# Transformer block: mLSTM, differential attention, retention, gated feed-forward

A Trainium2 kernel in Tile, and a series of changes to it. Each change is traced through the code, then its result is given.

The kernel normalizes and transposes the input, projects it with a seven-product block multiplication (`Unit`, `Seven`), runs three sequence branches, merges them, and ends with a gated feed-forward part. Most matrix products go through `mm3`, which takes each operand as a high and a low part and adds three matmuls in one PSUM bank. Dense work is the generator `dense`, and `weave` takes a number of its steps for each weight that a branch core yields. Tiles come from tagged slots: 32 of tag "T", 4 of "ws", 5 each of "wh" and "wl", and 4 PSUM banks each for "d" and "m". Semaphores are generated from the access history in code order, so a read is ordered behind a write only if the code emits the write first.

## The inputs

The reference program's inputs, by name, type and shape:

~~~text
x: float32 [1, 1024, 1024]
norm_gains: float32 [1, 4, 1024]
w_in: float32 [1, 1024, 14344]
mlstm_conv: float32 [1, 4, 2048]
mlstm_gate_bias: float32 [1, 2, 4]
diff_lambda: float32 [1, 4, 64]
diff_subln: float32 [1, 128]
w_mlstm_out: float32 [1, 1024, 1024]
w_diff_out: float32 [1, 1024, 1024]
w_ret_out: float32 [1, 1024, 1024]
w_out: float32 [1, 1024, 1024]
w_ffn_in: float32 [1, 1024, 5632]
w_ffn_out: float32 [1, 2816, 1024]
~~~

## The kernel

This version passes the check below. Parts that the changes do not touch are left out, as marked.

~~~python
import math
from contextlib import ExitStack
import concourse.bass as bass
import concourse.tile as tile
from concourse import mybir
from concourse._compat import with_exitstack
F32 = mybir.dt.float32
F32R = mybir.dt.float32r
BF16 = mybir.dt.bfloat16
AF = mybir.ActivationFunctionType
ALU = mybir.AluOpType
AX = mybir.AxisListType
P = 128
D = 1024
S = 1024
NT = S // P
KT = D // P
HALF = 512
EPS = 1e-6
MH = 4
HD = 256
DH = 8
FF = 2816
FB = FF // P
NEG = -1e30
C_MQ, C_MK, C_MV, C_MO = 0, 1024, 2048, 3072
C_IF = 4096
C_DQ, C_DK, C_DV = 4104, 5128, 6152
C_RQ, C_RK, C_RV, C_RG = 7176, 8200, 9224, 10248
C_G = 11272
N_T, N_WS, N_W, N_D, N_H = 32, 4, 5, 4, 14
@with_exitstack
def trunk(ctx: ExitStack, tc: tile.TileContext, x, norm_gains, w_in, mlstm_conv, mlstm_gate_bias,
# ... lines 34 to 39 left out
    const = ctx.enter_context(tc.tile_pool(name="const", bufs=1))
    pool = ctx.enter_context(tc.tile_pool(name="pool", bufs=2))
    dram = ctx.enter_context(tc.tile_pool(name="dram", bufs=1, space=bass.MemoryType.DRAM))
    psp = ctx.enter_context(tc.tile_pool(name="psp", bufs=8, space=bass.MemoryType.PSUM))
    counter = [0]
    def nm(s):
        counter[0] += 1
        return f"{s}_{counter[0]}"
    def big(shape, dtype=F32, name="t"):
        return pool.tile(shape, dtype, tag="T", bufs=N_T, name=nm(name))
    def small(shape, tag, dtype=F32, bufs=2):
        return pool.tile(shape, dtype, tag=tag, bufs=bufs, name=nm(tag))
    def psum(dense=False):
        return psp.tile([P, HALF], F32, tag="d" if dense else "m", bufs=N_D if dense else 8 - N_D, name=nm("ps"))
    ident = const.tile([P, P], F32, name="ident")
    tri = const.tile([P, P], F32, name="tri")
    retc = const.tile([P, 3 * MH], F32, name="retc")
    gbias = const.tile([P, 2 * MH], F32, name="gbias")
    expo = const.tile([P, 8], F32, name="expo")
    nc.gpsimd.memset(expo, -0.5)
    def gain(i):
        g = big([P, D], name=f"gain{i}")
        nc.scalar.dma_start(g, norm_gains[0, i:i + 1, :].broadcast_to([P, D]))
        return g
    b_dram = [dram.tile([D, S], F32, name=f"branch{i}") for i in range(3)]
    g_dram = [dram.tile([D, S], F32, name=f"gate{i}") for i in range(3)]
    y_dram = dram.tile([D, S], F32, name="y_dram")
    m_dram = dram.tile([MH, P, 8, S], F32, name="m_dram")
    r_dram = dram.tile([MH, P, 8, S], F32, name="r_dram")
    qk_dram = dram.tile([DH, 2, 2, P, S], F32, name="qk_dram")
    dv_dram = dram.tile([S, D], F32, name="dv_dram")
    x2_dram = dram.tile([S, D], F32, name="x2_dram")
    rows_dram = dram.tile([2, MH, S], F32, name="rows_dram")
    def halfs(sh):
        return slice(sh * HALF, (sh + 1) * HALF)
    def half_tile(shape=(P, HALF), dtype=F32):
        return pool.tile(list(shape), dtype, tag="s2k", bufs=N_H, name=nm("s2k"))
    def parts_tile(shape):
        return tuple(pool.tile(list(shape), F32R, tag=t, bufs=N_W, name=nm(t)) for t in ("wh", "wl"))
    def split_sbuf(hi, lo, src):
        nc.scalar.copy(hi, src)
        nc.vector.tensor_sub(lo, src, hi.bitcast(F32))
    def mm3(ps, lhs, rhs, start, stop, more=False):
        (lh, ll), (rh, rl) = lhs, rhs
        nc.tensor.matmul(ps, lh, rh, start=start, stop=False, skip_group_check=more)
        nc.tensor.matmul(ps, lh, rl, start=False, stop=False, skip_group_check=more)
        nc.tensor.matmul(ps, ll, rh, start=False, stop=stop, skip_group_check=more)
    class Act:
        def __init__(self, name):
            self.hi = [[None] * (KT // 2) for _ in range(2)]
            self.lo = [[None] * (KT // 2) for _ in range(2)]
            self.name = name
        def slot(self, sh, kt):
            kp = kt // 2
            if self.hi[sh][kp] is None:
                self.hi[sh][kp] = big([P, 2, HALF], F32R, self.name + "h")
                self.lo[sh][kp] = big([P, 2, HALF], F32R, self.name + "l")
            return self.hi[sh][kp][:, kt % 2, :], self.lo[sh][kp][:, kt % 2, :]
        def tile(self, kt, st):
            h, l = self.slot(st // 4, kt)
            c = slice((st % 4) * P, (st % 4 + 1) * P)
            return h[:, c], l[:, c]
    class Block:
        def __init__(self, specs, run, own=False):
            self.specs, self.run, self.own = specs, run, own
            self.stage = self.w = None
        def load(self):
            if self.stage is None:
                self.stage = []
                for src, shape in self.specs:
                    t = big(shape, F32, "ws") if self.own else pool.tile(shape, F32, tag="ws", bufs=N_WS, name=nm("ws"))
                    nc.sync.dma_start(t, src)
                    self.stage.append(t)
        def split(self):
            self.load()
            if self.w is None:
                self.w = []
                for t, (_, (p, nk, n)) in zip(self.stage, self.specs):
                    if self.own:
                        hi, lo = big([p, nk, n], F32R, "wh"), big([p, nk, n], F32R, "wl")
                        split_sbuf(hi, lo, t)
                        self.w.append([(hi[:, k, :], lo[:, k, :]) for k in range(nk)])
                        continue
                    steps = []
                    for k in range(0, nk, nk // 2):
                        hi, lo = parts_tile([p, nk // 2, n])
                        split_sbuf(hi, lo, t[:, k:k + nk // 2, :])
                        steps += [(hi[:, i, :], lo[:, i, :]) for i in range(nk // 2)]
                    self.w.append(steps)
                self.stage = ()
    def stream(blocks):
        for i, b in enumerate(blocks):
# ... lines 132 to 135 left out
            if after and i == 0:
                after[0].load()
            first = True
            for _ in b.run(b.w):
                if first:
                    if after:
                        after[0].split()
                    if len(after) > 1:
                        after[1].load()
                    first = False
                yield
            b.w = ()
            if i + 1 < len(blocks) and callable(blocks[i + 1]):
                blocks[i + 1]()
    def cols_of(w, c, n=P, k0=0, nk=KT):
        return w[k0 * P:(k0 + nk) * P, c:c + n].rearrange("(k p) c -> p k c", p=P), [P, nk, n]
    def proj_half(act, w, sh, evac):
        ps = psum(True)
        for kt in range(KT):
            mm3(ps, w[kt], act.slot(sh, kt), kt == 0, kt == KT - 1)
            if kt == 3:
                yield
        evac(ps, sh)
        yield
    def rsqrt(dst, ss, scale, tag):
        t = small([P, 1], tag + "v", bufs=4)
        nc.vector.tensor_scalar(t, ss, scale, EPS, op0=ALU.mult, op1=ALU.add)
        nc.gpsimd.tensor_tensor(dst, t, expo[:, 0:1], op=ALU.pow)
    def square_sum(src, n, tag):
        junk = small([P, n], "junk", BF16 if n > HALF else F32, bufs=1)
        ss = small([P, 1], tag + "s", bufs=4)
        nc.scalar.activation(junk, src, AF.Square, accum_out=ss)
        return ss
    def norm_factor(src):
        ss = square_sum(src, D, "x")
        rstd = small([P, 1], "xr", bufs=4)
        rsqrt(rstd, ss, 1.0 / D, "x")
        return rstd
    ROLES = ("A11", "A12", "A22", "S1", "S2", "S3", "S4")
    class Seven:
        def __init__(self):
            self.parts = {}
        def slot(self, role, q):
            if (role, q // 2) not in self.parts:
                self.parts[role, q // 2] = big([P, 2, HALF], F32R, role + "h"), big([P, 2, HALF], F32R, role + "l")
            return tuple(t[:, q % 2, :] for t in self.parts[role, q // 2])
        def put(self, role, i, src):
            self.slot(role, 2 * i)
            split_sbuf(*self.parts[role, i], src)
        def drop(self, role):
            for i in range(2):
                self.parts.pop((role, i))
    def turned(src, sh, g, seven, xs):
        for kt in range(KT) if sh == 0 else (4, 5, 0, 1, 6, 7, 2, 3):
            ps = psum()
            for i in range(4):
                nc.tensor.transpose(ps[:, i * P:(i + 1) * P], src[i][:, kt * P:(kt + 1) * P], ident)
            col = pcol[:, g + kt:g + kt + 1]
            role, q = "A" + str(sh + 1) + str(kt // 4 + 1), kt % 4
            if (role, q // 2) not in xs:
                xs[role, q // 2] = big([P, 2, HALF], name="hx")
            x = xs[role, q // 2][:, q % 2, :]
            if role == "A21":
                nc.scalar.activation(x, ps, AF.Copy, scale=col)
            else:
                h, l = seven.slot(role, q)
                nc.scalar.activation(h, ps, AF.Copy, scale=col)
                if kt % 2:
                    nc.vector.scalar_tensor_tensor(l, ps, col, h.bitcast(F32), op0=ALU.mult, op1=ALU.subtract)
                    nc.scalar.activation(x, ps, AF.Copy, scale=col)
                else:
                    nc.vector.tensor_scalar(x, ps, col, None, op0=ALU.mult)
                    nc.vector.tensor_sub(l, x, h.bitcast(F32))
            yield
    def left_sums(seven, xs):
        for role, dst, op, x, y in (("S1", "A22", ALU.add, "A21", "A22"), ("S2", "A22", ALU.subtract, "A22", "A11"),
                                    ("S3", "A21", ALU.subtract, "A11", "A21"), ("S4", "A12", ALU.subtract, "A12", "A22")):
            for i in range(2):
                nc.vector.tensor_tensor(xs[dst, i], xs[x, i], xs[y, i], op=op)
            for i in range(2):
                seven.put(role, i, xs[dst, i])
            yield
        xs.clear()
    LO, HI = slice(0, 4), slice(4, 8)
    class Unit:
        def __init__(self, seven, w, cols, evac, own=False):
            self.seven, self.src, self.cols, self.evac, self.own = seven, w, cols, evac, own
            self.w, self.raw, self.eng = {}, [None, None], nc.vector
        def load(self, u):
            self.raw[u] = big([P, KT, P], name="ws") if self.own else pool.tile([P, KT, P], F32, tag="ws", bufs=N_WS, name=nm("ws"))
            nc.sync.dma_start(self.raw[u], cols_of(self.src, self.cols[u])[0])
        def split(self, *roles):
            (b11, b21), (b12, b22) = ((t[:, LO, :], t[:, HI, :]) for t in self.raw)
            sub = {"T1": (b12, b12, b11), "T2": (b12, b22, b12), "T3": (b11, b12, b11), "T4": (b12, b21, b12)}
            for r in roles:
                if r in sub:
                    src = sub[r][0]
                    self.eng.tensor_tensor(*sub[r], op=ALU.subtract)
                else:
                    src = {"B11": b11, "B21": b21, "B22": b22}[r]
                self.w[r] = parts_tile([P, 4, P])
                split_sbuf(*self.w[r], src)
        def product(self, ps, right, left, more):
            wh, wl = self.w.pop(right)
            for q in range(4):
                mm3(ps, (wh[:, q, :], wl[:, q, :]), self.seven.slot(left, q), q == 0 and not more, q == 3, more)
        def kept(self, ps):
            t = half_tile()
            nc.scalar.copy(t, ps)
            return t
        def p1(self):
            self.x = psum(True)
            self.product(self.x, "B11", "A11", False)
            self.a = self.kept(self.x)
        def p2(self, dense=True):
            z = psum(dense)
            self.product(z, "B21", "A12", False)
            self.evac(0, 0, z, self.a)
        def p6(self):
            self.product(self.x, "T2", "S2", True)
            self.b = self.kept(self.x)
        def p5(self, dense=True):
            self.y = psum(dense)
            self.product(self.y, "T1", "S1", False)
            self.e = self.kept(self.y)
        def p7(self):
            self.product(self.x, "T3", "S3", True)
            self.evac(1, 1, self.x, self.e)
        def p3(self):
            self.product(self.y, "B22", "S4", True)
            self.evac(1, 0, self.y, self.b)
        def p4(self):
            self.product(self.x, "T4", "A22", True)
            self.evac(0, 1, self.x, None)
            self.x = self.y = self.a = self.b = self.e = None
    def steady(units):
        chain = list(units) + [None]
        for i in range(2):
            chain[0].load(i)
        chain[0].split("B11", "B21", "T1", "T2")
        for u, after in zip(chain, chain[1:]):
            yield from follow(u, after)
    def follow(u, after):
# ... lines 279 to 283 left out
        yield
        if after is not None:
            after.load(0)
            after.load(1)
        u.p6()
        u.split("T4")
        yield
        u.p5()
        if after is not None:
            after.split("B11")
        yield
        u.p7()
        if after is not None:
            after.split("B21")
        yield
        u.p3()
        if after is not None:
            after.split("T1")
        yield
        u.p4()
        if after is not None:
            after.split("T2")
        yield
    def begin(units, seven, xs, turns):
        a, b, c = units
        for u in units:
            u.eng = nc.gpsimd
        a.p1()
        a.p2(False)
        b.load(0)
        b.load(1)
        b.split("B11", "B21")
        for _ in range(3):
            next(turns, None)
        b.p1()
        b.p2(False)
        for _ in range(2):
            next(turns, None)
        c.load(0)
        c.load(1)
        c.split("B11", "B21")
        for _ in range(2):
            next(turns, None)
        c.p1()
        c.p2(False)
        for _ in turns:
            pass
        sums = left_sums(seven, xs)
        for u in units:
            u.split("T1")
        next(sums)
        for u in units:
            u.p5(False)
            u.split("T2")
        next(sums)
        for u in units:
            u.p6()
            u.split("T3")
        next(sums)
        for u in units:
            u.p7()
            u.split("B22")
        next(sums)
        for u in units:
            u.p3()
            u.split("T4")
        for u in units:
            u.p4()
    def total(ps, part):
        if part is None:
            part = half_tile()
            nc.scalar.copy(part, ps)
        else:
            nc.vector.tensor_add(part, ps, part)
        return part
    def stored(dst, func=None):
        def evac(j, sh, ps, part):
            if part is None:
                part = half_tile()
                nc.scalar.activation(part, ps, func or AF.Copy)
            else:
                nc.vector.tensor_add(part, ps, part)
                if func is not None:
                    nc.scalar.activation(part, part, func)
            nc.sync.dma_start(dst(j)[:, halfs(sh)], part)
        return evac
    def convolved(dst, blk):
        raw = {}
        def conv(j, sh):
            t = raw[j, sh]
            if sh == 0:
                nc.gpsimd.memset(t[:, 0:3], 0.0)
            else:
                nc.gpsimd.tensor_copy(t[:, 0:3], raw[j, 0][:, HALF:HALF + 3])
            r = half_tile()
# ... lines 379 to 418 left out
    u_col = const.tile([P, NT, MH], F32, name="u_col")
    em_col = const.tile([P, NT, MH], F32, name="em_col")
    gc = const.tile([P, NT, 2 * MH], F32, name="gc")
    pcol = const.tile([P, 88], F32, name="pcol")
    sub_col = const.tile([P, 1], F32, name="sub_col")
    neg_lam = const.tile([P, 1], F32, name="neg_lam")
# ... lines 425 to 496 left out
        def chunks(t):
            return t.rearrange("h (c l) -> h c l", l=P)
# ... lines 499 to 524 left out
    VA = HD + 2
    def chunk_of(src, u):
        t = u["ch"] = big([P, 8, P], name="ch")
        c = u["c"]
        nc.sync.dma_start(t, src[u["hd"]][:, :, c * P:(c + 1) * P])
    def natural(ch, i):
        ps = psum()
        for j in range(2):
            nc.tensor.transpose(ps[:, j * P:(j + 1) * P], ch[:, i + j, :], ident)
        return ps[:, :HD]
    def natural_k(ch, scale):
        ps = natural(ch, 2)
        kw = half_tile([P, 2, HD], F32R)
        nc.scalar.activation(kw[:, 0, :], ps, AF.Copy, scale=scale)
        nc.vector.scalar_tensor_tensor(kw[:, 1, :], ps, scale, kw[:, 0, :].bitcast(F32), op0=ALU.mult, op1=ALU.subtract)
        return kw
# ... lines 541 to 549 left out
    def both(t):
        return t[:, 0], t[:, 1]
    def cols_at(t, a, b):
        return t[0][:, a:b], t[1][:, a:b]
# ... lines 554 to 562 left out
    def scores_t(ch):
        ps = psum()
        for j in range(2):
            nc.tensor.matmul(ps[:, :P], ch[:, 2 + j, :], ch[:, j, :], start=j == 0, stop=j == 1)
        return ps[:, :P]
    def finish_chunk(u, spill):
        ps = psum()
        for j in range(2):
            nc.tensor.transpose(ps[:, j * P:(j + 1) * P], u["hn"][:, j * P:(j + 1) * P], ident)
        t = half_tile([P, 2, P])
        nc.vector.tensor_mul(t, ps[:, :HD].rearrange("p (j l) -> p j l", j=2), u["ch"][:, 4:6, :])
        c, hd = u["c"], u["hd"]
        nc.sync.dma_start(spill[hd * HD:(hd + 1) * HD, c * P:(c + 1) * P].rearrange("(j p) s -> p j s", p=P), t)
    def split_state(d):
        d["parts"] = half_tile([P, 2, d["st"].shape[2]], F32R), half_tile([P, 2, d["st"].shape[2]], F32R)
        split_sbuf(*d["parts"], d["st"])
    ml = [{} for _ in range(MH)]
    def mlstm_core():
# ... lines 581 to 637 left out
        def end(u):
            finish_chunk(u, b_dram[0])
            if u["c"] == NT - 1:
                ml[u["hd"]].clear()
        yield from pipelined(m_dram, 0, start, middle, end)
    def pipelined(src, first, start, middle, end):
        units = [dict(hd=hd, c=c) for hd in range(MH) for c in range(NT)]
        before = None
# ... lines 646 to 660 left out
    def diff_load(hd, sh, d):
        d["q", sh] = big([P, 2, HALF], F32R, "dq")
        d["k", sh] = [big([P, 2, HALF], F32R, "dk") for _ in range(2)]
        for i in range(2):
            q, k = (qk_dram[hd, j, i][:, halfs(sh)].rearrange("(c p) s -> p c s", c=2) for j in range(2))
            for a in range(2):
                nc.sync.dma_start(d["k", sh][i][64 * a:64 * a + 64].bitcast(F32), k)
            nc.sync.dma_start(d["q", sh][64 * i:64 * i + 64].bitcast(F32), q)
    def diff_load_v(hd, d):
        d["v"] = big([P, NT, P], name="dv")
        nc.sync.dma_start(d["v"], dv_dram[:, hd * P:(hd + 1) * P].rearrange("(t p) e -> p t e", p=P))
    diff_qk = [{} for _ in range(DH)]
    def half_cols(c):
        return slice((c % 4) * P, (c % 4 + 1) * P)
    def diff_core():
        ndist = dist[0]
        def scores(u):
            hd, qb = u["hd"], u["qb"]
            d = diff_qk[hd]
            slope = 2.0 ** (-8.0 * (hd + 1) / DH)
            kend = (qb + 1) * P
            off = S - kend
            parts = [(0, min(kend, HALF))] + ([(HALF, kend)] if kend > HALF else [])
            last = len(parts) - 1
            sb = u["sb"] = [big([P, kend], name="sb") if kend > HALF else half_tile([P, kend]) for _ in range(2)]
            mx = small([P, 2, 2], "mx", bufs=4)
            sm = u["sm"] = small([P, 2], "sm", bufs=4)
            for c in range(2):
                for n, (a, b) in enumerate(parts):
                    ps = psum()
                    for i in range(2):
                        nc.tensor.matmul(ps[:, :b - a], d["q", qb // 4][:, c, half_cols(qb)], d["k", n][i][:, c, :b - a],
                                         start=i == 0, stop=i == 1)
                    nc.vector.tensor_tensor_reduce(out=sb[c][:, a:b], in0=ps[:, :b - a], in1=ndist[:, off + a:off + b], scale=1.0,
                                                   scalar=-3.0e38 if n == 0 else mx[:, c, 0:1], op0=ALU.add, op1=ALU.max,
                                                   accum_out=mx[:, c, n:n + 1])
                nmx = small([P, 1], "nmx", bufs=4)
                nc.vector.tensor_scalar(nmx, mx[:, c, last:last + 1], -slope, None, op0=ALU.mult)
                nc.scalar.activation(sb[c], sb[c], AF.Exp, bias=nmx, scale=slope, accum_out=sm[:, c:c + 1])
        def weights(u):
            sb, sm = u["sb"], u["sm"]
            u["rec"] = small([P, 2], "rec", bufs=4)
            nc.vector.reciprocal(u["rec"], sm)
            rat = small([P, 1], "rat", bufs=4)
            nc.vector.tensor_scalar(rat, u["rec"][:, 1:2], sm[:, 0:1], neg_lam, op0=ALU.mult, op1=ALU.mult)
            nc.vector.scalar_tensor_tensor(sb[0], sb[1], rat, sb[0], op0=ALU.mult, op1=ALU.add)
        def turn(u):
            qb = u["qb"]
            u["at"] = []
            for g in range((qb + 4) // 4):
                n = min(4, qb + 1 - g * 4)
                ps = psum()
                for i in range(n):
                    kb = g * 4 + i
                    nc.tensor.transpose(ps[:, i * P:(i + 1) * P], u["sb"][0][:, kb * P:(kb + 1) * P], ident)
                at = half_tile()
                (nc.scalar.copy if g == 0 else nc.vector.tensor_copy)(at[:, :n * P], ps[:, :n * P])
                u["at"].append(at)
        def values(u):
            hd, qb = u["hd"], u["qb"]
            v = diff_qk[hd]["v"]
            o_ps = psum()
            for kb in range(qb + 1):
                nc.tensor.matmul(o_ps[:, :P], u["at"][kb // 4][:, half_cols(kb)], v[:, kb, :],
                                 start=kb == 0, stop=kb == qb)
            r1 = u["rec"][:, 0:1]
            ss = square_sum(o_ps[:, :P], P, "d")
            nc.vector.tensor_scalar(ss, ss, r1, r1, op0=ALU.mult, op1=ALU.mult)
            fac = small([P, 1], "dfac", bufs=4)
            rsqrt(fac, ss, 1.0 / P, "d")
            hn = u["hn"] = small([P, HD], "hk", bufs=2)
            nc.vector.tensor_scalar(hn[:, :P], o_ps[:, :P], fac, r1, op0=ALU.mult, op1=ALU.mult)
        out = {}
        def finish(u):
            hd, qb = u["hd"], u["qb"]
            sh = qb // 4
            if qb % 4 == 3:
                out["t"] = half_tile()
            ps = psum()
            nc.tensor.transpose(ps[:, :P], u["hn"][:, :P], ident)
            nc.scalar.activation(out["t"][:, half_cols(qb)], ps[:, :P], AF.Copy, scale=sub_col)
            if qb % 4 == 0:
                nc.sync.dma_start(b_dram[1][hd * P:(hd + 1) * P, halfs(sh)], out["t"])
        units = [dict(hd=hd, qb=qb) for hd in range(DH) for qb in reversed(range(NT))]
        scores(units[0])
        yield 20
# ... lines 747 to 749 left out
        for n, u in enumerate(units):
            hd, qb = u["hd"], u["qb"]
            later = units[n + 2] if n + 2 < len(units) else None
            if hd + 1 < DH:
                if qb == 4:
                    diff_load(hd + 1, 1, diff_qk[hd + 1])
                if qb == 3:
                    diff_load(hd + 1, 0, diff_qk[hd + 1])
                    diff_load_v(hd + 1, diff_qk[hd + 1])
            turn(u)
            if later is not None:
                scores(later)
            if n > 0:
                finish(units[n - 1])
            w = qb + 3
            yield w
            if n + 1 < len(units):
                weights(units[n + 1])
            values(u)
            if qb == 0:
                diff_qk[hd].clear()
            yield w
        finish(units[-1])
    rt = [{} for _ in range(MH)]
    def ret_core():
        retm = half_tile([P, MH, P])
        nc.scalar.dma_start(retm, c_ret)
        def start(u):
            hd, c = u["hd"], u["c"]
            d = rt[hd]
            ch = u["ch"]
            s_ps = scores_t(ch)
            if c < NT - 1:
                u["kw"] = natural_k(ch, retc[:, hd:hd + 1])
            u["v"] = natural_v(ch, False)
            n = 3 * P if c > 0 else P
            w = half_tile([P, n])
            nc.vector.tensor_mul(w[:, :P], s_ps, retm[:, hd, :])
            if c > 0:
                nc.vector.tensor_copy(w[:, P:].rearrange("p (j l) -> p j l", j=2), ch[:, 0:2, :])
            u["w"] = half_tile([P, n], F32R), half_tile([P, n], F32R)
            split_sbuf(*u["w"], w)
        def middle(u):
            hd, c = u["hd"], u["c"]
            d = rt[hd]
            num = chunk_products(u, d, HD)
            ss = square_sum(num[:, :HD], HD, "r")
            t = small([P, 1], "rv1", bufs=4)
            nc.vector.tensor_scalar(t, ss, retc[:, 2 * MH + hd:2 * MH + hd + 1], EPS, op0=ALU.mult, op1=ALU.add)
            fac = small([P, 1], "rfac", bufs=4)
            nc.gpsimd.tensor_tensor(fac, t, expo[:, 0:1], op=ALU.pow)
            if c < NT - 1:
                kv = psum()
                for j in range(2):
                    mm3(kv[:, j * HD:(j + 1) * HD], cols_at(both(u["kw"]), j * P, (j + 1) * P), both(u["v"]), True, True)
                kv = kv.rearrange("p (j e) -> p j e", j=2)
                if c == 0:
                    d["st"] = small([P, 2, HD], "st", bufs=1)
                    nc.vector.tensor_copy(d["st"], kv)
                else:
                    nc.vector.scalar_tensor_tensor(d["st"], d["st"], (1.0 - 2.0 ** (-5.0 - hd)) ** P, kv, op0=ALU.mult, op1=ALU.add)
                split_state(d)
            nc.vector.tensor_mul(fac, fac, retc[:, MH + hd:MH + hd + 1])
            u["hn"] = small([P, HD], "hk", bufs=2)
            nc.scalar.activation(u["hn"], num[:, :HD], AF.Copy, scale=fac)
        def end(u):
            finish_chunk(u, b_dram[2])
            if u["c"] == NT - 1:
                rt[u["hd"]].clear()
        yield from pipelined(r_dram, 4 * MH, start, middle, end)
    bT = [Act("b") for _ in range(3)]
    yT = Act("y")
    BRANCHES = (0, 2, 1)
    def load_branch(b, sh):
        for kt in range(KT):
            t = half_tile()
            nc.sync.dma_start(t, b_dram[b][kt * P:(kt + 1) * P, halfs(sh)])
            h, l = bT[b].slot(sh, kt)
            split_sbuf(h, l, t)
            if kt % 2:
                yield
    def beside(run, side, n):
        for _ in run:
            for _ in range(n):
                next(side, None)
            yield
        for _ in side:
            pass
    def merge_blocks(n):
        b = BRANCHES[n]
        def half(o, sh, w):
            rows = slice(o * P, (o + 1) * P)
            g, y = half_tile(), None
            nc.sync.dma_start(g, g_dram[b][rows, halfs(sh)])
            if n > 0:
                y = half_tile()
                nc.sync.dma_start(y, y_dram[rows, halfs(sh)])
            def evac(ps, sh):
                nc.vector.tensor_mul(g, ps, g)
                if n > 0:
                    nc.gpsimd.tensor_tensor(g, g, y, op=ALU.add)
                if n < 2:
                    nc.sync.dma_start(y_dram[rows, halfs(sh)], g)
                else:
                    h, l = yT.slot(sh, o)
                    split_sbuf(h, l, g)
            return proj_half(bT[b], w, sh, evac)
        def two(w, o, sides):
            for sh in range(2):
                steps = (s for j in range(2) for s in half(o + j, sh, w[j]))
                yield from beside(steps, sides[sh], 1)
        def one(o):
            def run(w):
                for sh in range(2):
                    yield from half(o, sh, w[0])
            return run
        def cols(o):
            return cols_of(w_branch[b], o * P)
        nothing = iter(())
        out = [Block([cols(0), cols(1)], lambda w: two(w, 0, (load_branch(b, 1), nothing)))]
        out += [Block([cols(o)], one(o)) for o in range(2, KT - 2)]
        side = load_branch(BRANCHES[n + 1], 0) if n < 2 else nothing
        out.append(Block([cols(KT - 2), cols(KT - 1)], lambda w: two(w, KT - 2, (nothing, side))))
        return out
    z = [[None] * 4 for _ in range(2)]
    gains = {}
    def norm_steps(sh, i):
        st = sh * 4 + i
        t = z[sh][i]
        xt = big([P, D], name="xr")
        nc.sync.dma_start(xt, x[st * P:(st + 1) * P, :])
        rstd = norm_factor(t)
        yield
        nc.vector.scalar_tensor_tensor(t, t, rstd, gains[1], op0=ALU.mult, op1=ALU.mult)
        nc.vector.tensor_add(xt, xt, t)
        nc.sync.dma_start(x2_dram[st * P:(st + 1) * P, :], xt)
        rstd = norm_factor(xt)
        yield
        nc.scalar.activation(t, xt, AF.Copy, scale=rstd)
    def out_blocks():
        acc = {}
        turns = {sh: turned(z[sh], sh, 80, h2, h2x) for sh in range(2)}
        def run_of(sh, ch, kp):
            def run(w):
                if sh == 0 and ch == 0 and kp == 0:
                    gains[1] = gain(1)
                if kp == 0:
                    acc["ps"] = [psum(ch == 0) for _ in range(4)]
                for i in range(4):
                    for a in range(2):
                        kt = kp * 2 + a
                        mm3(acc["ps"][i], yT.tile(kt, sh * 4 + i), w[0][a], kt == 0, kt == KT - 1)
                    if i % 2:
                        yield
                if sh == 1 and kp == KT // 2 - 1:
                    for _ in range(2):
                        next(turns[0], None)
                if kp == KT // 2 - 1:
                    for i in range(4):
                        if ch == 0:
                            z[sh][i] = big([P, D], name="z")
                        (nc.scalar.copy if i % 2 else nc.vector.tensor_copy)(z[sh][i][:, halfs(ch)], acc["ps"][i])
                    if ch == 1:
                        steps = [norm_steps(sh, i) for i in range(4)]
                        for _ in range(3):
                            for g in steps:
                                next(g, None)
            return run
        def run_last(w):
            before = []
            ups[0].load(0)
            ups[0].load(1)
            for i in range(4):
                ps = psum(True)
                for kt in range(KT):
                    mm3(ps, yT.tile(kt, 4 + i), w[kt // 2][kt % 2], kt == 0, kt == KT - 1)
                    if kt == 3:
                        next(turns[0], None)
                        for g in before:
                            next(g, None)
                        yield
                next(turns[0], None)
                nc.scalar.copy(z[1][i][:, halfs(1)], ps)
                for g in before:
                    next(g, None)
                before = before[-1:] + [norm_steps(1, i)]
                next(before[-1])
                yield
            for _ in turns[0]:
                pass
            z[0][:] = [None] * 4
            ups[0].split("B11", "B21")
            for _ in range(2):
                for g in before:
                    next(g, None)
        out = [Block([cols_of(w_out, ch * HALF, HALF, kp * 2, 2)], run_of(sh, ch, kp))
               for sh, ch in ((0, 0), (0, 1), (1, 0)) for kp in range(KT // 2)]
        out.append(Block([cols_of(w_out, HALF, HALF, kp * 2, 2) for kp in range(KT // 2)], run_last, own=True))
        return out, turns[1]
    NP = FB // 2
    hid = {r: dram.tile([NP, P, HALF], F32, name=f"hid_{r}") for r in ROLES}
    h2 = Seven()
    h2x = {}
    def gated():
        h = {}
        def evac(j, sh, ps, part):
            if (j, sh) == (0, 1):
                part = half_tile()
                nc.scalar.activation(part, ps, AF.Silu)
            else:
                nc.vector.tensor_add(part, ps, part)
                if j == 0:
# ... lines 962 to 967 left out
        return evac, h
    def up(blk, own=False):
        evac, h = gated()
        u = Unit(h2, w_ffn_in, (blk * P, FF + blk * P), evac, own)
        u.blk, u.h = blk, h
        return u
    def keep(role, p, t):
        nc.sync.dma_start(hid[role][p], t)
    def keep_hidden(first, second):
# ... lines 977 to 1001 left out
    def down():
        f = [None] * NT
        w = []
        def load(p):
            w.append([big([P, D], name="wd") for _ in range(2)])
            for i in range(2):
                nc.sync.dma_start(w[p][i], w_ffn_out[(2 * p + i) * P:(2 * p + i + 1) * P, :])
        def right(role, p):
            b11, b12, b21, b22 = (w[p][i][:, halfs(ch)] for i in range(2) for ch in range(2))
            if role == "B11":
# ... lines 1012 to 1049 left out
        def operands():
            k = done[0]
            make(k + 1)
            load_left(k + 4)
            done[0] += 1
            o, ready[k] = ready[k], None
            return o
# ... lines 1057 to 1060 left out
        def step(ps, o, j, first, last, more):
            mm3(ps, cols_at(o[0], j * P, (j + 1) * P), o[1], first and not more, last, more)
        def product(ps, more):
            for p in range(NP):
                o = operands()
                for j in range(4):
                    step(ps[j], o, j, p == 0, p == NP - 1, more)
        def finish(st, xt, s2):
            ss = small([P, 1], "xs", bufs=4)
            nc.vector.tensor_add(ss, s2[:, 0:1], s2[:, 1:2])
            rstd = small([P, 1], "xr", bufs=4)
            rsqrt(rstd, ss, 1.0 / D, "x")
            for ch in range(2):
                cs = halfs(ch)
                nc.vector.scalar_tensor_tensor(f[st][:, cs], f[st][:, cs], rstd, gains[3][:, cs], op0=ALU.mult, op1=ALU.mult)
                nc.vector.tensor_add(xt[:, cs], xt[:, cs], f[st][:, cs])
                nc.sync.dma_start(out[st * P:(st + 1) * P, cs], xt[:, cs])
        def squares(st, ch, s2, src=None):
            junk = small([P, HALF], "junk", bufs=1)
            nc.scalar.activation(junk, f[st][:, halfs(ch)] if src is None else src, AF.Square, accum_out=s2[:, ch:ch + 1])
        def x2_of(st):
            xt = big([P, D], name="x2")
            nc.sync.dma_start(xt, x2_dram[st * P:(st + 1) * P, :])
            return xt
# ... lines 1085 to 1131 left out
    hT, hx = Seven(), {}
    def of(cols, evac, own=False):
        return Unit(hT, w_in, cols, evac, own)
    def head(dst, cols, kinds, hd):
        for i, (c, evac) in enumerate(zip(cols, kinds)):
            c += hd * HD
            yield of((c, c + P), evac(lambda j, i=i: dst[hd][:, 2 * i + j, :], hd))
# ... lines 1139 to 1160 left out
    def projections():
        n = 7 * (len(units) - 3)
        side = load_branch(BRANCHES[0], 0)
        for i, _ in enumerate(steady(units[3:])):
# ... lines 1165 to 1176 left out
            if i == n - 1:
                for r in ROLES:
                    hT.drop(r)
                merges[0].split()
            yield
    def need(n):
        while made[0] < n:
            next(dense)
    merges = [b for n in range(3) for b in merge_blocks(n)]
    more, turns = out_blocks()
    def everything():
        yield from projections()
        yield from stream(merges + more)
    dense = everything()
    nc.scalar.dma_start(ident, c_ident)
    hn = []
    def load_x(n):
        for _ in range(n):
            st = len(hn)
            xt = big([P, D], name="x")
            nc.sync.dma_start(xt, x[st * P:(st + 1) * P, :])
            hn.append(xt)
    def normed(st):
        rstd = norm_factor(hn[st])
        nc.vector.tensor_scalar(hn[st], hn[st], rstd, None, op0=ALU.mult)
    load_x(4)
    units[0].load(0)
    units[0].load(1)
    nc.scalar.activation(expo[:, 1:2], expo[:, 0:1], AF.Silu)
    prow = half_tile([P, P])
    nc.vector.memset(prow, 0.0)
    nc.scalar.dma_start(prow[0:64, :], mlstm_conv[0].rearrange("j (b p) -> (j b) p", p=P))
    nc.scalar.dma_start(prow[64:65, :], diff_subln)
    for i in (0, 2):
        nc.scalar.dma_start(prow[72 + 4 * i:80 + 4 * i, :], norm_gains[0, i, :].rearrange("(k p) -> k p", p=P))
    nc.scalar.dma_start(tri, c_tri)
    nc.scalar.dma_start(retc, c_retcol)
    nc.scalar.dma_start(gbias, mlstm_gate_bias.rearrange("o i h -> o (i h)").broadcast_to([P, 2 * MH]))
    for st in range(4):
        normed(st)
        load_x(1)
    ps = psum()
    nc.tensor.transpose(ps[:, :P], prow, ident)
    nc.vector.tensor_copy(pcol, ps[:, :88])
    nc.vector.tensor_scalar(sub_col, pcol[:, 64:65], 1.0 - lam_init, None, op0=ALU.mult)
    units[0].split("B11", "B21")
    for _ in turned(hn[:4], 0, 72, hT, hx):
        pass
    for st in range(4, NT):
        normed(st)
    begin(units[:3], hT, hx, turned(hn[4:], 1, 72, hT, hx))
    hn.clear()
    made[0] = 3
    gate_products()
    rows_steps = gate_rows()
    for i in range(14):
        next(dense)
        next(rows_steps, None)
    for _ in rows_steps:
        pass
    def weave(core, rate):
        owed = 0.0
        for w in core:
            owed += rate * w
            while owed >= 1.0:
                next(dense, None)
                owed -= 1.0
    weave(mlstm_core(), 2.6)
    weave(ret_core(), 2.6)
    need(len(units))
    weave(diff_core(), 63 / 892)
    for _ in dense:
        pass
    begin(ups[:3], h2, h2x, turns)
    z[1][:] = [None] * 4
    second = down()
    feed_forward(second)
    for _ in second:
        pass
_INS = ["x", "norm_gains", "w_in", "mlstm_conv", "mlstm_gate_bias", "diff_lambda", "diff_subln",
        "w_mlstm_out", "w_diff_out", "w_ret_out", "w_out", "w_ffn_in", "w_ffn_out"]
_OUTS = [((1, S, D), "float32")]
def _constants():
# ... lines 1260 to 1268 left out
    gl = gam[None, :] ** (i[:, None] + 1.0)
    col = np.concatenate([zeta, gl, gl * gl / HD], axis=1)
    reset = np.ones((MH, S))
    reset[:, ::P] = 0.0
    return {"c_ident": np.eye(P, dtype=f), "c_dist": dist.astype(f), "c_tri": tri.astype(f), "c_ret": ret.astype(f),
            "c_retcol": col.astype(f), "c_reset": reset.astype(f)}
def kernel(**inputs):
# ... lines 1276 to 1284 left out
    for name, a in given.items():
        a = _np.ascontiguousarray(a)
        arrays[f"in_{name}_dram"] = a
        args.append(nc.dram_tensor(f"in_{name}_dram", a.shape, _mybir.dt.from_np(a.dtype), kind="ExternalInput").ap())
    for i, (shape, dtype) in enumerate(_OUTS):
        dt = _mybir.dt.from_np(_np.dtype(dtype))
        args.append(nc.dram_tensor(f"out_{i}_dram", shape, dt, kind="ExternalOutput").ap())
# ... lines 1292 to 1297 left out
~~~

## The check

Each version is built for the chip and then run in the instruction-level simulator with its race detector on. The run must end, and the outputs must be finite and agree with the reference within bounds. A version can fail by a data race (a PSUM bank conflict among them), a semaphore race, a deadlock, NaN or inf, wrong values, a read of memory that it has not written, or a refusal by the build. The simulator fills memory that was never written with NaN and refuses most reads of bytes that still belong to an earlier tile. Tile gives a tile its slot at its first write; tiles of one tag take their slots in the order in which the code first writes them, while other ready work may be reordered; a deadlock over slots is found when the kernel is built.

## Change 1, to the kernel above

~~~diff
--- before.py
+++ after.py
@@ -185,7 +185,7 @@
         def drop(self, role):
             for i in range(2):
                 self.parts.pop((role, i))
-    def turned(src, sh, g, seven, xs):
+    def turned(src, sh, g, seven, xs, marks=None):
         for kt in range(KT) if sh == 0 else (4, 5, 0, 1, 6, 7, 2, 3):
             ps = psum()
             for i in range(4):
@@ -199,7 +199,9 @@
                 nc.scalar.activation(x, ps, AF.Copy, scale=col)
             else:
                 h, l = seven.slot(role, q)
-                nc.scalar.activation(h, ps, AF.Copy, scale=col)
+                done = nc.scalar.activation(h, ps, AF.Copy, scale=col)
+                if marks is not None:
+                    marks.append(done)
                 if kt % 2:
                     nc.vector.scalar_tensor_tensor(l, ps, col, h.bitcast(F32), op0=ALU.mult, op1=ALU.subtract)
                     nc.scalar.activation(x, ps, AF.Copy, scale=col)
@@ -220,7 +222,7 @@
     class Unit:
         def __init__(self, seven, w, cols, evac, own=False):
             self.seven, self.src, self.cols, self.evac, self.own = seven, w, cols, evac, own
-            self.w, self.raw, self.eng = {}, [None, None], nc.vector
+            self.w, self.raw = {}, [None, None]
         def load(self, u):
             self.raw[u] = big([P, KT, P], name="ws") if self.own else pool.tile([P, KT, P], F32, tag="ws", bufs=N_WS, name=nm("ws"))
             nc.sync.dma_start(self.raw[u], cols_of(self.src, self.cols[u])[0])
@@ -230,7 +232,7 @@
             for r in roles:
                 if r in sub:
                     src = sub[r][0]
-                    self.eng.tensor_tensor(*sub[r], op=ALU.subtract)
+                    nc.vector.tensor_sub(*sub[r])
                 else:
                     src = {"B11": b11, "B21": b21, "B22": b22}[r]
                 self.w[r] = parts_tile([P, 4, P])
@@ -306,21 +308,20 @@
         yield
     def begin(units, seven, xs, turns):
         a, b, c = units
-        for u in units:
-            u.eng = nc.gpsimd
+        for u in (b, c):
+            if u.raw[0] is None:
+                u.load(0)
+                u.load(1)
         a.p1()
         a.p2(False)
-        b.load(0)
-        b.load(1)
         b.split("B11", "B21")
         for _ in range(3):
             next(turns, None)
         b.p1()
         b.p2(False)
+        a.split("T1")
         for _ in range(2):
             next(turns, None)
-        c.load(0)
-        c.load(1)
         c.split("B11", "B21")
         for _ in range(2):
             next(turns, None)
@@ -329,26 +330,13 @@
         for _ in turns:
             pass
         sums = left_sums(seven, xs)
-        for u in units:
-            u.split("T1")
         next(sums)
-        for u in units:
-            u.p5(False)
-            u.split("T2")
-        next(sums)
-        for u in units:
-            u.p6()
-            u.split("T3")
-        next(sums)
-        for u in units:
-            u.p7()
-            u.split("B22")
-        next(sums)
-        for u in units:
-            u.p3()
-            u.split("T4")
-        for u in units:
-            u.p4()
+        for role, p in (("T1", "p5"), ("T2", "p6"), ("T3", "p7"), ("B22", "p3"), ("T4", "p4")):
+            for u in units:
+                if role != "T1" or u is not a:
+                    u.split(role)
+                getattr(u, p)(*([False] if p == "p5" else []))
+            next(sums, None)
     def total(ps, part):
         if part is None:
             part = half_tile()
@@ -719,7 +707,7 @@
         def values(u):
             hd, qb = u["hd"], u["qb"]
             v = diff_qk[hd]["v"]
-            o_ps = psum()
+            o_ps = psum(True)
             for kb in range(qb + 1):
                 nc.tensor.matmul(o_ps[:, :P], u["at"][kb // 4][:, half_cols(kb)], v[:, kb, :],
                                  start=kb == 0, stop=kb == qb)
~~~

The change reorders `begin` so that each unit splits a role just before its product, loads `b` and `c` earlier, moves the weight subtractions to `nc.vector`, and gives `o_ps` the tag "d". Two things are to be checked: whether the earlier loads in `begin` find slots that need no later work to free them, and whether `o_ps` and the interleaved `dense` tiles fit in the `N_D` slots.

Each `Unit` keeps two `raw` tiles until its "T4" split, which stands after `c.load(1)` in the old order too. The six tiles of `a`, `b` and `c` are live together either way, and no other "ws" stage is pending, since the last `Block` is `own`. On entry, tag "T" holds 8 tiles of A11 and A12 parts, 4 of `xs` and 4 sources. Even six `raw` tiles there make 22, and `turns` adds 8 for A21 and A22: 30 of 32. The early loads wait for nothing later. Per unit the roles still run "T1", "T2", "T3", "B22", "T4", and the loop skips the "T1" that `a` already has.

`o_ps` is written and read inside `values` with no yield between. In the merges `proj_half` leaves one "d" tile open across a yield, so two of `N_D` = 4 are used. The four of `acc["ps"]` come only after 3 × 32 merge steps, while the rate grants 63. The Trainium skill's PSUM page clears bits per 2 KiB bank, and each tile is its own bank.

Verdict: it passes the check.

Result: the version passed the check.

## Change 2, on top of change 1

~~~diff
--- before.py
+++ after.py
@@ -161,13 +161,14 @@
         t = small([P, 1], tag + "v", bufs=4)
         nc.vector.tensor_scalar(t, ss, scale, EPS, op0=ALU.mult, op1=ALU.add)
         nc.gpsimd.tensor_tensor(dst, t, expo[:, 0:1], op=ALU.pow)
-    def square_sum(src, n, tag):
-        junk = small([P, n], "junk", BF16 if n > HALF else F32, bufs=1)
+    def square_sum(src, n, tag, junk=None):
+        if junk is None:
+            junk = small([P, n], "junk", BF16 if n > HALF else F32, bufs=1)
         ss = small([P, 1], tag + "s", bufs=4)
         nc.scalar.activation(junk, src, AF.Square, accum_out=ss)
         return ss
-    def norm_factor(src):
-        ss = square_sum(src, D, "x")
+    def norm_factor(src, junk=None):
+        ss = square_sum(src, D, "x", junk)
         rstd = small([P, 1], "xr", bufs=4)
         rsqrt(rstd, ss, 1.0 / D, "x")
         return rstd
@@ -747,10 +748,10 @@
             turn(u)
             if later is not None:
                 scores(later)
+            w = qb + 3
+            yield w
             if n > 0:
                 finish(units[n - 1])
-            w = qb + 3
-            yield w
             if n + 1 < len(units):
                 weights(units[n + 1])
             values(u)
@@ -845,7 +846,7 @@
         def two(w, o, sides):
             for sh in range(2):
                 steps = (s for j in range(2) for s in half(o + j, sh, w[j]))
-                yield from beside(steps, sides[sh], 1)
+                yield from beside(steps, sides[sh], 2)
         def one(o):
             def run(w):
                 for sh in range(2):
@@ -871,7 +872,7 @@
         nc.vector.scalar_tensor_tensor(t, t, rstd, gains[1], op0=ALU.mult, op1=ALU.mult)
         nc.vector.tensor_add(xt, xt, t)
         nc.sync.dma_start(x2_dram[st * P:(st + 1) * P, :], xt)
-        rstd = norm_factor(xt)
+        rstd = norm_factor(xt, t)
         yield
         nc.scalar.activation(t, xt, AF.Copy, scale=rstd)
     def out_blocks():
@@ -904,32 +905,25 @@
                                 next(g, None)
             return run
         def run_last(w):
-            before = []
-            ups[0].load(0)
-            ups[0].load(1)
+            for u in ups[:2]:
+                u.load(0)
+                u.load(1)
             for i in range(4):
                 ps = psum(True)
                 for kt in range(KT):
                     mm3(ps, yT.tile(kt, 4 + i), w[kt // 2][kt % 2], kt == 0, kt == KT - 1)
                     if kt == 3:
                         next(turns[0], None)
-                        for g in before:
-                            next(g, None)
                         yield
+                nc.scalar.copy(z[1][i][:, halfs(1)], ps)
+                for _ in norm_steps(1, i):
+                    pass
                 next(turns[0], None)
-                nc.scalar.copy(z[1][i][:, halfs(1)], ps)
-                for g in before:
-                    next(g, None)
-                before = before[-1:] + [norm_steps(1, i)]
-                next(before[-1])
                 yield
             for _ in turns[0]:
                 pass
             z[0][:] = [None] * 4
             ups[0].split("B11", "B21")
-            for _ in range(2):
-                for g in before:
-                    next(g, None)
         out = [Block([cols_of(w_out, ch * HALF, HALF, kp * 2, 2)], run_of(sh, ch, kp))
                for sh, ch in ((0, 0), (0, 1), (1, 0)) for kp in range(KT // 2)]
         out.append(Block([cols_of(w_out, HALF, HALF, kp * 2, 2) for kp in range(KT // 2)], run_last, own=True))
@@ -1188,8 +1182,9 @@
         rstd = norm_factor(hn[st])
         nc.vector.tensor_scalar(hn[st], hn[st], rstd, None, op0=ALU.mult)
     load_x(4)
-    units[0].load(0)
-    units[0].load(1)
+    for u in units[:3]:
+        u.load(0)
+        u.load(1)
     nc.scalar.activation(expo[:, 1:2], expo[:, 0:1], AF.Silu)
     prow = half_tile([P, P])
     nc.vector.memset(prow, 0.0)
@@ -1208,10 +1203,12 @@
     nc.vector.tensor_copy(pcol, ps[:, :88])
     nc.vector.tensor_scalar(sub_col, pcol[:, 64:65], 1.0 - lam_init, None, op0=ALU.mult)
     units[0].split("B11", "B21")
-    for _ in turned(hn[:4], 0, 72, hT, hx):
+    marks = []
+    for _ in turned(hn[:4], 0, 72, hT, hx, marks):
         pass
     for st in range(4, NT):
-        normed(st)
+        with tc.issue_after(marks[st - 2].ins):
+            normed(st)
     begin(units[:3], hT, hx, turned(hn[4:], 1, 72, hT, hx))
     hn.clear()
     made[0] = 3
~~~

The change moves `finish` after the first yield in `diff_core`, doubles the side steps in `two`, reuses `t` as `junk`, loads units earlier, simplifies `run_last`, and queues `normed` behind `marks`. Two things are to be checked: whether every `load_branch` read of `b_dram[1]` follows the `finish` that writes those rows, and whether `t` holds nothing still needed when `norm_factor(xt, t)` overwrites it.

`finish` stores half 0 of rows `hd` of `b_dram[1]` at `qb` 0. For `hd` 7 that is unit 63, whose store comes from `finish(units[-1])`, behind the last yield. Each merge yields 8 + 4 × 4 + 8 = 32 dense steps. The second merge's last four, 61 to 64, carry `load_branch` of branch 1, half 0, as their side. With two side steps each, step 61 emits `kt` 0 to 3 and step 62 emits `kt` 4 to 7.

At `63 / 892`, step 62 falls due at weight 62 × 892 / 63 = 877.8 of 892, the core's whole weight by the rate's denominator (the printed yields sum to 852, and lines 747 to 749 are left out). After unit 61 only 4 + 4 + 3 + 3 = 14 remain, so its second yield, at 878, releases the step. The load of `kt` 7 is emitted before any store to half 0 of those rows, so it has no write to wait for. It reads never-written memory, which the simulator fills with NaN.

At the second place, `nc.vector.tensor_add(xt, xt, t)` reads `t` before the Square overwrites it, and the closing Copy rewrites it whole. That place holds.

Verdict: it produces NaN or inf.

Result: the version produced NaN or inf.

~~~text
NonfiniteError: branch1_73 has 65536 nan elements, 100%
~~~

## Change 3, on top of change 1

~~~diff
--- before.py
+++ after.py
@@ -161,13 +161,14 @@
         t = small([P, 1], tag + "v", bufs=4)
         nc.vector.tensor_scalar(t, ss, scale, EPS, op0=ALU.mult, op1=ALU.add)
         nc.gpsimd.tensor_tensor(dst, t, expo[:, 0:1], op=ALU.pow)
-    def square_sum(src, n, tag):
-        junk = small([P, n], "junk", BF16 if n > HALF else F32, bufs=1)
+    def square_sum(src, n, tag, junk=None):
+        if junk is None:
+            junk = small([P, n], "junk", BF16 if n > HALF else F32, bufs=1)
         ss = small([P, 1], tag + "s", bufs=4)
         nc.scalar.activation(junk, src, AF.Square, accum_out=ss)
         return ss
-    def norm_factor(src):
-        ss = square_sum(src, D, "x")
+    def norm_factor(src, junk=None):
+        ss = square_sum(src, D, "x", junk)
         rstd = small([P, 1], "xr", bufs=4)
         rsqrt(rstd, ss, 1.0 / D, "x")
         return rstd
@@ -747,10 +748,10 @@
             turn(u)
             if later is not None:
                 scores(later)
+            w = qb + 3
+            yield w
             if n > 0:
                 finish(units[n - 1])
-            w = qb + 3
-            yield w
             if n + 1 < len(units):
                 weights(units[n + 1])
             values(u)
@@ -845,7 +846,7 @@
         def two(w, o, sides):
             for sh in range(2):
                 steps = (s for j in range(2) for s in half(o + j, sh, w[j]))
-                yield from beside(steps, sides[sh], 1)
+                yield from beside(steps, sides[sh], 2)
         def one(o):
             def run(w):
                 for sh in range(2):
@@ -871,7 +872,7 @@
         nc.vector.scalar_tensor_tensor(t, t, rstd, gains[1], op0=ALU.mult, op1=ALU.mult)
         nc.vector.tensor_add(xt, xt, t)
         nc.sync.dma_start(x2_dram[st * P:(st + 1) * P, :], xt)
-        rstd = norm_factor(xt)
+        rstd = norm_factor(xt, t)
         yield
         nc.scalar.activation(t, xt, AF.Copy, scale=rstd)
     def out_blocks():
@@ -904,32 +905,25 @@
                                 next(g, None)
             return run
         def run_last(w):
-            before = []
-            ups[0].load(0)
-            ups[0].load(1)
+            for u in ups[:2]:
+                u.load(0)
+                u.load(1)
             for i in range(4):
                 ps = psum(True)
                 for kt in range(KT):
                     mm3(ps, yT.tile(kt, 4 + i), w[kt // 2][kt % 2], kt == 0, kt == KT - 1)
                     if kt == 3:
                         next(turns[0], None)
-                        for g in before:
-                            next(g, None)
                         yield
+                nc.scalar.copy(z[1][i][:, halfs(1)], ps)
+                for _ in norm_steps(1, i):
+                    pass
                 next(turns[0], None)
-                nc.scalar.copy(z[1][i][:, halfs(1)], ps)
-                for g in before:
-                    next(g, None)
-                before = before[-1:] + [norm_steps(1, i)]
-                next(before[-1])
                 yield
             for _ in turns[0]:
                 pass
             z[0][:] = [None] * 4
             ups[0].split("B11", "B21")
-            for _ in range(2):
-                for g in before:
-                    next(g, None)
         out = [Block([cols_of(w_out, ch * HALF, HALF, kp * 2, 2)], run_of(sh, ch, kp))
                for sh, ch in ((0, 0), (0, 1), (1, 0)) for kp in range(KT // 2)]
         out.append(Block([cols_of(w_out, HALF, HALF, kp * 2, 2) for kp in range(KT // 2)], run_last, own=True))
@@ -1188,8 +1182,9 @@
         rstd = norm_factor(hn[st])
         nc.vector.tensor_scalar(hn[st], hn[st], rstd, None, op0=ALU.mult)
     load_x(4)
-    units[0].load(0)
-    units[0].load(1)
+    for u in units[:3]:
+        u.load(0)
+        u.load(1)
     nc.scalar.activation(expo[:, 1:2], expo[:, 0:1], AF.Silu)
     prow = half_tile([P, P])
     nc.vector.memset(prow, 0.0)
@@ -1208,10 +1203,12 @@
     nc.vector.tensor_copy(pcol, ps[:, :88])
     nc.vector.tensor_scalar(sub_col, pcol[:, 64:65], 1.0 - lam_init, None, op0=ALU.mult)
     units[0].split("B11", "B21")
-    for _ in turned(hn[:4], 0, 72, hT, hx):
+    marks = []
+    for _ in turned(hn[:4], 0, 72, hT, hx, marks):
         pass
     for st in range(4, NT):
-        normed(st)
+        with tc.issue_after(marks[st - 2].ins):
+            normed(st)
     begin(units[:3], hT, hx, turned(hn[4:], 1, 72, hT, hx))
     hn.clear()
     made[0] = 3
@@ -1232,7 +1229,7 @@
     weave(mlstm_core(), 2.6)
     weave(ret_core(), 2.6)
     need(len(units))
-    weave(diff_core(), 63 / 892)
+    weave(diff_core(), 60 / 892)
     for _ in dense:
         pass
     begin(ups[:3], h2, h2x, turns)
~~~

The change delays `finish` in `diff_core`, runs two side steps per step in `two`, lowers the diff weave rate to `60 / 892`, passes `t` as `junk`, loads units earlier, and queues `normed` behind `marks`. Two things are to be checked: whether the earlier unit loads leave enough slots of their tags, and whether each `load_branch` read of `b_dram[1]` comes after the `finish` that stores those rows.

The six `raw` tiles of `units[:3]` live until "T4" in `begin`, after both positions of the loads, so "ws" holds the same set, and nothing else of that tag is written between. Were all six in "T", 8 `hn` tiles, 6 `raw` and 12 of the first `turned` make 26 of 32. In `run_last` the `Block` is `own`, so the four tiles of `ups[:2]` meet no pending "ws" stage. In "T" they would join 8 weight parts, 8 of `yT`, 8 `z`, 1 gain and 3 of the first turned pair: 32 of 32. Later pairs and `xt` then wait for the weight parts and `yT`; the matmuls that free these write "d" banks, copied into `z` tiles already held, so they need no new slot of "T".

Each merge yields 32 dense steps, and the side that reads half 0 of `b_dram[1]` starts at step 61. The rate `60 / 892` grants 60 steps over 892 of weight. `weave` runs its core to the end, so `finish(units[-1])` is emitted before `for _ in dense:` reaches step 61, and every load waits for its store. The moved `finish` still precedes `values(u)`, and `tensor_add` reads `t` before it serves as `junk`.

Verdict: it passes the check.

Result: the version passed the check.

## Change 4, on top of change 3

~~~diff
--- before.py
+++ after.py
@@ -331,13 +331,26 @@
         for _ in turns:
             pass
         sums = left_sums(seven, xs)
+        for u in units:
+            u.split("T1")
         next(sums)
-        for role, p in (("T1", "p5"), ("T2", "p6"), ("T3", "p7"), ("B22", "p3"), ("T4", "p4")):
-            for u in units:
-                if role != "T1" or u is not a:
-                    u.split(role)
-                getattr(u, p)(*([False] if p == "p5" else []))
-            next(sums, None)
+        for u in units:
+            u.p5(False)
+            u.split("T2")
+        next(sums)
+        for u in units:
+            u.p6()
+            u.split("T3")
+        next(sums)
+        for u in units:
+            u.p7()
+            u.split("B22")
+        next(sums)
+        for u in units:
+            u.p3()
+            u.split("T4")
+        for u in units:
+            u.p4()
     def total(ps, part):
         if part is None:
             part = half_tile()
@@ -708,7 +721,7 @@
         def values(u):
             hd, qb = u["hd"], u["qb"]
             v = diff_qk[hd]["v"]
-            o_ps = psum(True)
+            o_ps = psum()
             for kb in range(qb + 1):
                 nc.tensor.matmul(o_ps[:, :P], u["at"][kb // 4][:, half_cols(kb)], v[:, kb, :],
                                  start=kb == 0, stop=kb == qb)
~~~

The change unrolls the role loop of `begin` into separate passes over `units`, splitting each role one pass ahead of its product, and allocates `o_ps` in `values` with `psum()`. Two things are to be checked: whether the in-place subtraction for "T1" is applied exactly once to each unit's `raw`, and whether `o_ps` and the other tiles of tag "m" fit in its slots.

`begin` keeps `a.split("T1")` after `b.p2(False)`, and the new pass `for u in units:` calls `u.split("T1")` for `a`, `b` and `c`. The entry `"T1": (b12, b12, b11)` writes b12 − b11 back into `raw`. For `b` and `c` this happens once. For `a` it happens twice, leaving B12 − 2·B11, and the second pair of parts replaces the first in `self.w`. "T2" and "T3" of `a` are then off by +B11 and "T4" by −B11. With S2 = S1 − A11, block (1, 0) gains −S1·B11 + S2·B11 = −A11·B11. Block (1, 1) gains −A21·B11, while (0, 1) cancels.

`o_ps` now takes tag "m", with 4 slots. The banks of `scores`, `turn` and `finish` are read right after their writes, both readers of `o_ps` stand in `values`, and the merges keep only "d" open, so this place holds.

`begin` serves `units[:3]` and `ups[:3]`, so the second column block of `units[0]` and of `ups[0]` is finite but wrong.

Verdict: it gives wrong values.

Result: the version gave wrong values.

~~~text
output 0 (1, 1024, 1024): relative error 1.588e-01 (under 2e-2 is asked for); farthest at (0, 999, 914): 1.4415459632873535 for -0.22709524631500244
~~~
